# FFN weight preparation: forming two of the Strassen-Winograd weight sums with accumulating DMAs and reusing the raw tile for the others

A Trainium2 kernel in Tile, reviewed for correctness before it was run.

## The reference

~~~python
import math
import jax, jax.numpy as jnp
from jax import lax
import numpy as np
D_MODEL = 1024
BATCH = 1
SEQ = 512
DEPTH = 2
N_META = 16
CHUNK = 128
D_MIX = D_MODEL
RET_HEADS = 4
RET_DK = 128
RET_DV = 128
RET_WIDTH = RET_HEADS * RET_DV
RET_THETA = 10000.0
DIFF_HEADS = 4
DIFF_D = 64
DIFF_DV = 2 * DIFF_D
DIFF_WIDTH = DIFF_HEADS * DIFF_DV
ROPE_THETA = 500000.0
ROPE_DIMS = DIFF_D // 4
D_FF = 2816
EPS = 1e-6
IN_SIZES = (
    RET_HEADS * RET_DK,
    RET_HEADS * RET_DK,
    RET_WIDTH,
    RET_WIDTH,
    DIFF_HEADS * 2 * DIFF_D,
    DIFF_HEADS * 2 * DIFF_D,
    DIFF_WIDTH,
)
D_IN = sum(IN_SIZES)
kernel_name = "hymba_retnet_diffattn_macaron"
def rmsnorm(x, g):
    xf = x.astype(jnp.float32)
    y = xf * lax.rsqrt(jnp.mean(xf * xf, axis=-1, keepdims=True) + EPS)
    return (y * g.astype(jnp.float32)).astype(x.dtype)
def swiglu(x, w_gate, w_up, w_down):
    return (jax.nn.silu(x @ w_gate) * (x @ w_up)) @ w_down
def retention_rotate(x, pos):
    d = x.shape[-1]
    angle = RET_THETA ** (-jnp.linspace(0.0, 1.0, d // 2, dtype=jnp.float32))
    freqs = pos[:, None] * angle[None, :]
    cos = jnp.cos(freqs)[None, :, None, :]
    sin = jnp.sin(freqs)[None, :, None, :]
    x1, x2 = x[..., 0::2], x[..., 1::2]
    out = jnp.stack([x1 * cos - x2 * sin, x1 * sin + x2 * cos], axis=-1)
    return out.reshape(x.shape)
def partial_rope(x, pos):
    r = ROPE_DIMS
    inv = ROPE_THETA ** (-jnp.arange(0, r, 2, dtype=jnp.float32) / r)
    freqs = pos[:, None] * inv[None, :]
    emb = jnp.concatenate([freqs, freqs], axis=-1)
    cos = jnp.cos(emb)[None, :, None, None, :]
    sin = jnp.sin(emb)[None, :, None, None, :]
    xr, xp = x[..., :r], x[..., r:]
    rot = jnp.concatenate([-xr[..., r // 2:], xr[..., :r // 2]], axis=-1)
    return jnp.concatenate([xr * cos + rot * sin, xp], axis=-1)
def retention_group(q, k, v, g, gn_w):
    B, T = q.shape[0], q.shape[1]
    f32 = jnp.float32
    pos = jnp.arange(T, dtype=f32)
    q = retention_rotate(q.reshape(B, T, RET_HEADS, RET_DK).astype(f32), pos)
    k = retention_rotate(k.reshape(B, T, RET_HEADS, RET_DK).astype(f32), pos) * (RET_DK ** -0.5)
    v = v.reshape(B, T, RET_HEADS, RET_DV).astype(f32)
    n_chunks = -(-T // CHUNK)
    pad = n_chunks * CHUNK - T
    def to_chunks(t):
        t = jnp.pad(t, ((0, 0), (pad, 0), (0, 0), (0, 0)))
        return t.reshape(B, n_chunks, CHUNK, t.shape[2], t.shape[3]).transpose(0, 3, 1, 2, 4)
    qc, kc, vc = to_chunks(q), to_chunks(k), to_chunks(v)
    log_gamma = jnp.log(1.0 - 2.0 ** (-5.0 - jnp.arange(RET_HEADS, dtype=f32)))
    idx = jnp.arange(CHUNK, dtype=f32)
    rel = idx[:, None] - idx[None, :]
    decay_intra = jnp.where(rel >= 0, jnp.exp(log_gamma[:, None, None] * jnp.maximum(rel, 0.0)), 0.0)
    k_decay = jnp.exp(log_gamma[:, None] * (CHUNK - 1 - idx)[None, :])
    q_decay = jnp.exp(log_gamma[:, None] * (idx + 1.0)[None, :])
    chunk_decay = jnp.exp(log_gamma * CHUNK)
    scores = jnp.einsum('bhnid,bhnjd->bhnij', qc, kc) * decay_intra[None, :, None]
    o_intra = jnp.einsum('bhnij,bhnje->bhnie', scores, vc)
    chunk_state = jnp.einsum('bhnjd,bhnje,hj->bhnde', kc, vc, k_decay)
    def step(R, s):
        return R * chunk_decay[None, :, None, None] + s, R
    R0 = jnp.zeros((B, RET_HEADS, RET_DK, RET_DV), f32)
    _, R_prev = lax.scan(step, R0, jnp.moveaxis(chunk_state, 2, 0))
    R_prev = jnp.moveaxis(R_prev, 0, 2)
    o_cross = jnp.einsum('bhnid,bhnde,hi->bhnie', qc, R_prev, q_decay)
    o = (o_intra + o_cross).transpose(0, 2, 3, 1, 4).reshape(B, n_chunks * CHUNK, RET_HEADS, RET_DV)[:, pad:]
    mu = jnp.mean(o, axis=-1, keepdims=True)
    var = jnp.mean((o - mu) ** 2, axis=-1, keepdims=True)
    o = ((o - mu) * lax.rsqrt(var + EPS)).reshape(B, T, RET_WIDTH) * gn_w.astype(f32)
    return (jax.nn.silu(g.astype(f32)) * o).astype(g.dtype)
def diff_attention_group(q, k, v, subln_w, lq1, lk1, lq2, lk2, lambda_init):
    B, T = q.shape[0], q.shape[1]
    f32 = jnp.float32
    pos = jnp.arange(T, dtype=f32)
    q = partial_rope(q.reshape(B, T, DIFF_HEADS, 2, DIFF_D).astype(f32), pos)
    k = partial_rope(k.reshape(B, T, DIFF_HEADS, 2, DIFF_D).astype(f32), pos)
    v = v.reshape(B, T, DIFF_HEADS, DIFF_DV).astype(f32)
    lam = (jnp.exp(jnp.sum(lq1.astype(f32) * lk1.astype(f32)))
           - jnp.exp(jnp.sum(lq2.astype(f32) * lk2.astype(f32))) + lambda_init)
    n_blocks = -(-T // CHUNK)
    pad = n_blocks * CHUNK - T
    q = jnp.pad(q, ((0, 0), (pad, 0), (0, 0), (0, 0), (0, 0))).transpose(0, 2, 3, 1, 4)
    k = jnp.pad(k, ((0, 0), (pad, 0), (0, 0), (0, 0), (0, 0))).transpose(0, 2, 3, 1, 4)
    v = jnp.pad(v, ((0, 0), (pad, 0), (0, 0), (0, 0))).transpose(0, 2, 1, 3)
    scale = DIFF_D ** -0.5
    outs = []
    for nb in range(n_blocks):
        n_keys = (nb + 1) * CHUNK
        qb = q[:, :, :, nb * CHUNK:(nb + 1) * CHUNK]
        s = jnp.einsum('bhmid,bhmjd->bhmij', qb, k[:, :, :, :n_keys]) * scale
        qi = nb * CHUNK + jnp.arange(CHUNK)
        kj = jnp.arange(n_keys)
        allowed = (kj[None, :] <= qi[:, None]) & (kj[None, :] >= pad)
        p = jax.nn.softmax(jnp.where(allowed, s, -1e30), axis=-1)
        a = p[:, :, 0] - lam * p[:, :, 1]
        outs.append(jnp.einsum('bhij,bhje->bhie', a, v[:, :, :n_keys]))
    o = jnp.concatenate(outs, axis=2)[:, :, pad:].transpose(0, 2, 1, 3)
    o = o * lax.rsqrt(jnp.mean(o * o, axis=-1, keepdims=True) + EPS) * subln_w.astype(f32)
    o = o * (1.0 - lambda_init)
    return o.reshape(B, T, DIFF_WIDTH).astype(q.dtype)
def setup_inputs(seed: int = 0) -> dict:
    key = jax.random.key(seed)
    ks = jax.random.split(key, 24)
    f32 = jnp.float32
    nrm = lambda k, shape, s: jax.random.normal(k, shape, f32) * s
    gain = lambda k, shape: 1.0 + 0.1 * jax.random.normal(k, shape, f32)
    return {
        "x": jax.random.normal(ks[0], (BATCH, SEQ, D_MODEL), f32),
        "meta_tokens": nrm(ks[1], (N_META, D_MODEL), 1.0),
        "ffn1_norm": gain(ks[2], (DEPTH, D_MODEL)),
        "ffn1_w_gate": nrm(ks[3], (DEPTH, D_MODEL, D_FF), D_MODEL ** -0.5),
        "ffn1_w_up": nrm(ks[4], (DEPTH, D_MODEL, D_FF), D_MODEL ** -0.5),
        "ffn1_w_down": nrm(ks[5], (DEPTH, D_FF, D_MODEL), D_FF ** -0.5),
        "mix_norm": gain(ks[6], (DEPTH, D_MODEL)),
        "w_in": nrm(ks[7], (DEPTH, D_MODEL, D_IN), D_MODEL ** -0.5),
        "ret_gn_w": gain(ks[8], (DEPTH, RET_WIDTH)),
        "diff_subln_w": gain(ks[9], (DEPTH, DIFF_DV)),
        "diff_lambda_q1": nrm(ks[10], (DEPTH, DIFF_D), 0.1),
        "diff_lambda_k1": nrm(ks[11], (DEPTH, DIFF_D), 0.1),
        "diff_lambda_q2": nrm(ks[12], (DEPTH, DIFF_D), 0.1),
        "diff_lambda_k2": nrm(ks[13], (DEPTH, DIFF_D), 0.1),
        "w_out": nrm(ks[14], (DEPTH, D_MIX, D_MODEL), D_MIX ** -0.5),
        "ffn2_norm": gain(ks[15], (DEPTH, D_MODEL)),
        "ffn2_w_gate": nrm(ks[16], (DEPTH, D_MODEL, D_FF), D_MODEL ** -0.5),
        "ffn2_w_up": nrm(ks[17], (DEPTH, D_MODEL, D_FF), D_MODEL ** -0.5),
        "ffn2_w_down": nrm(ks[18], (DEPTH, D_FF, D_MODEL), D_FF ** -0.5),
        "final_norm": gain(ks[19], (D_MODEL,)),
    }
def reference(x, meta_tokens, ffn1_norm, ffn1_w_gate, ffn1_w_up, ffn1_w_down,
              mix_norm, w_in, ret_gn_w, diff_subln_w, diff_lambda_q1, diff_lambda_k1,
              diff_lambda_q2, diff_lambda_k2, w_out, ffn2_norm, ffn2_w_gate,
              ffn2_w_up, ffn2_w_down, final_norm):
    B = x.shape[0]
    meta = jnp.broadcast_to(meta_tokens.astype(x.dtype)[None], (B, N_META, D_MODEL))
    h = jnp.concatenate([meta, x], axis=1)
    offs = np.cumsum((0,) + IN_SIZES)
    for l in range(DEPTH):
        h = h + 0.5 * swiglu(rmsnorm(h, ffn1_norm[l]), ffn1_w_gate[l], ffn1_w_up[l], ffn1_w_down[l])
        proj = rmsnorm(h, mix_norm[l]) @ w_in[l]
        parts = [proj[..., int(offs[i]):int(offs[i + 1])] for i in range(len(IN_SIZES))]
        rq, rk, rv, rg, dq, dk, dv = parts
        lambda_init = 0.8 - 0.6 * math.exp(-0.3 * l)
        y_ret = retention_group(rq, rk, rv, rg, ret_gn_w[l])
        y_diff = diff_attention_group(dq, dk, dv, diff_subln_w[l], diff_lambda_q1[l],
                                      diff_lambda_k1[l], diff_lambda_q2[l], diff_lambda_k2[l],
                                      lambda_init)
        h = h + jnp.concatenate([y_ret, y_diff], axis=-1) @ w_out[l]
        h = h + 0.5 * swiglu(rmsnorm(h, ffn2_norm[l]), ffn2_w_gate[l], ffn2_w_up[l], ffn2_w_down[l])
    h = rmsnorm(h, final_norm)
    return h[:, N_META:]
_drawn_inputs = setup_inputs
def setup_inputs(seed=0):
    import zlib
    import numpy as np
    out = dict(_drawn_inputs(seed))
    spreads = {}
    factors = {}
    for name, (base, spread) in spreads.items():
        noise = np.random.default_rng([zlib.crc32(name.encode()), seed]).standard_normal(out[name].shape)
        drawn = base * np.exp(spread * noise) if base else spread * noise
        out[name] = __import__('jax').numpy.asarray(drawn.astype(out[name].dtype))
    for name, factor in factors.items():
        out[name] = (out[name] * factor).astype(out[name].dtype)
    return out
~~~

## The kernel before

This version passed the check below.

Parts that the change does not touch are left out, as marked.

~~~python
import math
from contextlib import ExitStack
import concourse.bass as bass
import concourse.tile as tile
from concourse import mybir
from concourse._compat import with_exitstack
F32 = mybir.dt.float32
F32R = mybir.dt.float32r
AF = mybir.ActivationFunctionType
ALU = mybir.AluOpType
AX = mybir.AxisListType
D = 1024
T = 528
NM = 16
KD = 8
FF = 2816
KF = 22
DEPTH = 2
EPS = 1e-6
HEADS = 4
LNEXP = "natural_log_exp_and_others"
SILU = "silu_and_others"
FULL = ([(0, 264, 248), (264, 528, 512)], 0, T, 248)
LAST = ([(16, 528, 0)], 16, 512, 0)
LAST_A = ([(16, 272, 0)], 16, 256, 0)
LAST_B = ([(272, 528, 0)], 272, 256, 0)
def down_order(kind, final):
    if kind != "last" or not final:
        md = LAST if kind == "last" else FULL
        return [(m, md) for m in (PAIRED if kind == "pairs" else range(KD))]
    return [(m, LAST) for m in range(KD - 2)] + [(m, p) for p in (LAST_A, LAST_B) for m in (KD - 2, KD - 1)]
FFN_CHUNKS = ((0, 8), (8, 16), (16, 22))
PAIRED = (0, 4, 1, 5, 2, 6, 3, 7)
def ffn_steps():
    for c, (a, b) in enumerate(FFN_CHUNKS):
        for m in range(a + (c > 0), b):
            yield "gu", m
        if b < KF:
            yield "gu", b
        yield "down", (a, b), b == KF
DIFF_N = [16 + 128 * i for i in range(5)]
DIFF_OFF = [sum(DIFF_N[:i]) for i in range(5)]
PAD_OFF = [64 * i * (i + 1) for i in range(5)]
RET_N = [528 - 128 * j for j in range(5)]
RET_OFF = [sum(RET_N[:j]) for j in range(5)]
class Weights:
    def __init__(self, nc, pool, plan, ahead, dma_ahead):
        self.nc, self.pool, self.plan = nc, pool, plan
        self.ahead, self.dma_ahead = ahead, dma_ahead
        self.raw, self.parts = {}, {}
        self.n_dma = self.n_split = self.n_used = 0
        self.extra, self.turn = None, 0
        self.gen, self.hold = None, True
    def raw_tile(self):
        return self.pool.tile([128, 1024], F32, tag="wraw", name="wraw", bufs=RAW_BUFS)
    def start(self):
        srcs, n, kind = self.plan[0]
        self.raw[0] = [self.raw_tile() for _ in srcs]
        self.n_dma = 1
        for t, src in zip(self.raw[0], srcs):
            for c in (slice(0, 512), slice(512, 1024)):
                self.nc.sync.dma_start(out=t[:, c], in_=src[:, c])
                yield
    def advance_dma(self, upto):
        nc = self.nc
        while self.n_dma < min(upto, len(self.plan)):
            srcs, n, kind = self.plan[self.n_dma]
            self.raw[self.n_dma] = [self.raw_tile() for _ in srcs]
            for t, src in zip(self.raw[self.n_dma], srcs):
                nc.sync.dma_start(out=t[:, :n], in_=src)
            self.n_dma += 1
    def parts_tile(self, own):
        pool, tag = self.pool, "w"
        if own and self.extra is not None:
            if self.turn // 3 % 2:
                pool, tag = self.extra, "x"
            self.turn += 1
        return [pool.tile([128, 1024], F32R, tag=tag + p, name=tag + p, bufs=3) for p in ("hi", "lo")]
    def split(self, parts, t, eng=None):
        hi, lo = parts
        self.nc.scalar.activation(out=hi, in_=t, func=AF.Copy)
        (eng or self.nc.vector).tensor_tensor(out=lo, in0=t, in1=hi.bitcast(F32), op=ALU.subtract)
    def sums(self, i):
        nc = self.nc
        self.advance_dma(i + 1)
        top, bot = self.raw.pop(i)
        a11, a12, a21, a22 = (t[:, c] for t in (top, bot) for c in (slice(0, 512), slice(512, 1024)))
        S = self.extra.tile([128, 2048], F32, tag="wsum", name="wsum")
        s2, s3, s1, s4 = (S[:, 512 * k:512 * k + 512] for k in range(4))
        g1 = self.parts_tile(True)
        ops = self.parts[i] = {}
        def put(names, parts):
            for k, name in enumerate(names):
                ops[name] = tuple(p[:, 512 * k:512 * k + 512] for p in parts)
        self.split(g1, top)
        put(("A11", "A12"), g1)
        yield
        nc.vector.tensor_tensor(out=s1, in0=a21, in1=a22, op=ALU.add)
        nc.vector.tensor_tensor(out=s3, in0=a21, in1=a11, op=ALU.add)
        yield
        nc.vector.tensor_tensor(out=s2, in0=s1, in1=a11, op=ALU.add)
        nc.gpsimd.tensor_tensor(out=s4, in0=s2, in1=a12, op=ALU.add)
        yield
        g2 = self.parts_tile(True)
        self.split(g2, S[:, 0:1024])
        put(("S2", "S3"), g2)
        yield
        g4 = [self.extra.tile([128, 512], F32R, tag="y" + p, name="y" + p, bufs=2) for p in ("hi", "lo")]
        self.split(g4, a22)
        put(("A22",), g4)
        yield
        g3 = self.parts_tile(True)
        self.split(g3, S[:, 1024:2048])
        put(("S1", "S4"), g3)
    def advance_split(self, upto):
        nc = self.nc
        while self.n_split < min(upto, len(self.plan)):
            i = self.n_split
            srcs, n, kind = self.plan[i]
            if kind == "pair":
                return
            self.advance_dma(i + 1)
            t, = self.raw.pop(i)
            if kind == "center":
                mu = self.pool.tile([128, 8], F32, tag="wmu", name="wmu", bufs=2)
                v = t.rearrange("p (k c) -> p k c", k=8)
                nc.vector.tensor_reduce(out=mu, in_=v, axis=AX.X, op=ALU.add)
                nc.vector.tensor_scalar(out=mu, in0=mu, scalar1=1.0 / 128, scalar2=None, op0=ALU.mult)
                nc.vector.tensor_tensor(
                    out=v, in0=v, in1=mu.unsqueeze(2).to_broadcast([128, 8, 128]), op=ALU.subtract
                )
            parts = self.parts_tile(kind == "ffn")
            self.split([p[:, :n] for p in parts], t[:, :n], nc.gpsimd if kind == "mix" and i % 2 else None)
            self.parts[i] = parts
            self.n_split += 1
    def step(self):
        if self.gen is not None:
            if next(self.gen, self) is not self:
                return True
            self.gen = None
        i = self.n_split
        if self.hold or i >= len(self.plan) or i > self.n_used + self.ahead:
            return False
        if self.plan[i][2] != "pair":
            self.advance_split(i + 1)
        elif i <= self.n_used + 1:
            self.n_split += 1
            self.gen, self.at = self.sums(i), i
            next(self.gen)
        else:
            return False
        return True
    def ready(self, i):
        while self.n_split <= i or self.gen is not None and self.at == i:
            assert self.step(), (i, self.n_split, self.n_used)
    def take(self):
        i = self.n_used
        if self.plan[i][2] == "pair":
            self.ready(i)
        else:
            self.advance_split(i + 1 + self.ahead)
        self.n_used += 1
        self.advance_dma(i + 1 + self.ahead + self.dma_ahead)
        return self.parts.pop(i)
RAW_BUFS = 4
@with_exitstack
def trunk(ctx, tc, hT, gains, wgu, wd, win, wout, gnw, sublnw, lam, ret_cs, diff_cs, dtab, mask, out):
    nc = tc.nc
    const = ctx.enter_context(tc.tile_pool(name="const", bufs=1))
    psum = ctx.enter_context(tc.tile_pool(name="psum", bufs=2, space=bass.MemoryType.PSUM))
    def stage_kind(l, f):
        return "pairs" if f == 1 and l < DEPTH - 1 else "last" if f == 1 else "mix"
    plan = []
    for l in range(DEPTH):
        for f in range(2):
            if f == 1:
                for name, h in mix_order():
                    plan.append(((win[l, WIN_INDEX[name] + h],), 1024, "center" if name == "rv" else "mix"))
                for m in PAIRED:
                    plan.append(((wout[l, m],), 1024, "mix"))
            for what, *args in ffn_steps():
                if what == "gu":
                    m, = args
                    plan.append(((wgu[l, f, m, 0], wgu[l, f, m, 1]), 1024, "pair"))
                else:
                    (a, b), final = args
                    for m, _ in down_order(stage_kind(l, f), final):
                        plan.append(((wd[l, f, m, :, a * 128:b * 128],), (b - a) * 128, "ffn"))
    W = Weights(nc, const, plan, 2, 2)
    slabs = const.tile([128, KD, T], F32, name="slabs")
    h = [slabs[:, k, :] for k in range(KD)]
    XH = const.tile([128, 4 * 7 * 264], F32R, name="XH")
    XL = const.tile([128, 4 * 7 * 264], F32R, name="XL")
    xh = [XH[:, k * T:(k + 1) * T] for k in range(KD)]
    xl = [XL[:, k * T:(k + 1) * T] for k in range(KD)]
    x_free = KD * T
    ones = const.tile([128, 128], F32R, name="ones")
    ident = const.tile([128, 128], F32, name="ident")
    gain = const.tile([128, 7 * KD], F32, name="gain")
    gn = const.tile([128, DEPTH * HEADS], F32, name="gn")
    sub = const.tile([128, DEPTH], F32, name="sub")
    nlam = const.tile([128, DEPTH], F32, name="nlam")
    acc = const.tile([128, T], F32, name="acc")
    r = const.tile([128, T], F32, name="r")
    sums = []
    tables = {"load": None, "users": []}
    nosync = mybir.DependencyInfo(mybir.DependencyClass.NoSync, mybir.DependencyReason.DATA)
    def act_table(name):
        load = nc.scalar.preload_act_table_set(name)
        for u in tables["users"]:
            tc.add_manual_dep(load.ins, u.ins.name, nosync, reason="table order")
        if tables["load"] is not None:
            tc.add_manual_dep(load.ins, tables["load"].ins.name, nosync, reason="table order")
        tables["load"], tables["users"] = load, []
    def act_fn(**kw):
        i = nc.scalar.activation(**kw)
        tc.add_manual_dep(i.ins, tables["load"].ins.name, nosync, reason="table order")
        tables["users"].append(i)
    def row(pool, tag, dt=F32, bufs=1):
        return pool.tile([128, T], dt, tag=tag, name=tag, bufs=bufs)
    def pair(tag="pa"):
        return psum.tile([128, 1024], F32, tag=tag, name=tag)
    def split3(ps, lhi, llo, rhi, rlo, spans, start, stop):
        seq = [(lhi, rhi), (llo, rhi), (lhi, rlo)]
        for n, (a, b) in enumerate(seq):
            for c0, c1, o in spans:
                nc.tensor.matmul(
                    out=ps[:, o:o + c1 - c0], lhsT=a, rhs=b[:, c0:c1],
                    start=start and n == 0, stop=stop and n == 2,
                )
    def accumulate(ps, mode, srcs, chunk, k0, nk):
        hi, lo = chunk
        for k, (a, b) in enumerate(srcs, k0):
            s = slice(k % 8 * 128, k % 8 * 128 + 128)
            split3(ps, hi[:, s], lo[:, s], a, b, mode[0], k == 0, k == nk - 1)
    def view(ps, mode):
        return ps[:, mode[3]:mode[3] + mode[2]]
    def project(mode, srcs, tag="pm"):
        ps = pair(tag)
        for k in range(0, len(srcs), 8):
            accumulate(ps, mode, srcs[k:k + 8], W.take(), k, len(srcs))
        return view(ps, mode)
    def cols(t, mode):
        return t[:, mode[1]:mode[1] + mode[2]]
    def post_x(m, g, mode):
        gc = gain[:, g * KD + m:g * KD + m + 1]
        hm, a, b = cols(h[m], mode), cols(xh[m], mode), cols(xl[m], mode)
        if g == 3 * DEPTH:
            nc.scalar.activation(out=hm, in_=hm, func=AF.Copy, scale=gc)
            return
        nc.scalar.activation(out=a, in_=hm, func=AF.Copy, scale=gc)
        nc.vector.scalar_tensor_tensor(
            out=b, in0=hm, scalar=gc, in1=a.bitcast(F32), op0=ALU.mult, op1=ALU.subtract
        )
    B_NAMES = ("B11", "B22", "B21", "T1", "T3", "T2", "T4")
    def operand(name, k, w):
        o = (7 * k + B_NAMES.index(name)) * w
        return XH[:, o:o + w], XL[:, o:o + w]
    held = {}
    def post_pair(m, g, mode, pool):
        w = mode[2] // 2
        k = m % 4
        if m < 4:
            held[k] = pool.tile([128, 1056], F32, tag="gu", name="xb", bufs=2)
        xb = held[k]
        hm = cols(h[m], mode)
        o = m // 4 * 2 * w
        nc.scalar.activation(out=xb[:, o:o + 2 * w], in_=hm, func=AF.Copy, scale=gain[:, g * KD + m:g * KD + m + 1])
        def split(first, n, src):
            c = slice((7 * k + first) * w, (7 * k + first + n) * w)
            nc.scalar.activation(out=XH[:, c], in_=src, func=AF.Copy)
            nc.vector.tensor_tensor(out=XL[:, c], in0=src, in1=XH[:, c].bitcast(F32), op=ALU.subtract)
        if m < 4:
            split(0, 1, xb[:, w:2 * w])
            return
        del held[k]
        b22, b21 = xb[:, 2 * w:3 * w], xb[:, 3 * w:4 * w]
        split(1, 2, xb[:, 2 * w:4 * w])
        t = pool.tile([128, 1056], F32, tag="gu", name="xt", bufs=2)
        t1, t2, t4 = (t[:, n * w:n * w + w] for n in (0, 2, 3))
        nc.vector.tensor_tensor(
            out=t[:, 0:2 * w].rearrange("p (a c) -> p a c", a=2), in0=xb[:, w:3 * w].rearrange("p (a c) -> p a c", a=2),
            in1=xb[:, 0:w].unsqueeze(1).to_broadcast([128, 2, w]), op=ALU.subtract,
        )
        nc.vector.scalar_tensor_tensor(out=t2, in0=t1, scalar=-1.0, in1=b22, op0=ALU.mult, op1=ALU.subtract)
        nc.vector.scalar_tensor_tensor(out=t4, in0=t2, scalar=-1.0, in1=b21, op0=ALU.mult, op1=ALU.subtract)
        split(3, 4, t[:, 0:4 * w])
    def post_sq(m, mode, first, end, last=False, pool_squares=False):
        hm, total = cols(h[m], mode), cols(acc, mode)
        apart = last and end
        sq = total if first else cols(row(const, "sq", bufs=2), mode)
        if apart:
            nc.vector.tensor_tensor(out=sq, in0=hm, in1=hm, op=ALU.mult)
        elif pool_squares:
            nc.gpsimd.tensor_tensor(out=sq, in0=hm, in1=hm, op=ALU.mult)
        else:
            nc.scalar.activation(out=sq, in_=hm, func=AF.Square)
        if not first and not apart:
            add = nc.vector if end or pool_squares and m % 2 else nc.gpsimd
            add.tensor_tensor(out=total, in0=total, in1=sq, op=ALU.add)
        if not end:
            return
        srcs = []
        for p, src in enumerate((total, sq) if apart else (total,)):
            parts = [row(const, f"acc{p}{q}", F32R) for q in "hl"]
            hi, lo = (cols(t, mode) for t in parts)
            if p:
                nc.scalar.activation(out=hi, in_=hm, func=AF.Square)
            else:
                nc.scalar.activation(out=hi, in_=src, func=AF.Copy)
            nc.vector.tensor_tensor(out=lo, in0=src, in1=hi.bitcast(F32), op=ALU.subtract)
            srcs += parts
        sums.append(srcs)
    def post_h(m, g, mode, kind, pool=None):
# ... lines 315 to 321 left out
    def col_sum(srcs, mode):
        ps = pair()
        for c0, c1, o in mode[0]:
            for i, src in enumerate(srcs):
                nc.tensor.matmul(
                    out=ps[:, o:o + c1 - c0], lhsT=ones, rhs=src[:, c0:c1], start=i == 0, stop=i == len(srcs) - 1
                )
        return ps[:, mode[3]:mode[3] + mode[2]]
    def rsqrt_into(dst, s, n, mode):
        a, y0 = (cols(row(const, "sq", bufs=2), mode) for _ in range(2))
        nc.vector.tensor_scalar(out=a, in0=s, scalar1=1.0 / n, scalar2=EPS, op0=ALU.mult, op1=ALU.add)
        act_fn(out=y0, in_=a, func=AF.Ln)
        act_fn(out=y0, in_=y0, func=AF.Exp, scale=-0.5)
        nc.vector.tensor_tensor(out=a, in0=a, in1=y0, op=ALU.mult)
        nc.vector.scalar_tensor_tensor(out=a, in0=a, scalar=-0.5, in1=y0, op0=ALU.mult, op1=ALU.mult)
        nc.vector.scalar_tensor_tensor(out=dst, in0=a, scalar=1.5, in1=y0, op0=ALU.add, op1=ALU.mult)
    def norm_end(mode):
        rsqrt_into(cols(r, mode), col_sum(sums.pop(0), mode), D, mode)
    def finish(mode):
        norm_end(mode)
        c0, c1 = mode[1], mode[1] + mode[2]
        for m in range(0, KD, 2):
            for i, eng in enumerate((nc.vector, nc.gpsimd if m in (2, 4) else nc.vector)):
                o = cols(h[m + i], mode)
                eng.tensor_tensor(out=o, in0=o, in1=cols(r, mode), op=ALU.mult)
# ... lines 347 to 349 left out
    PRODUCTS = {
        "P1": ("a", "A11", "B11"), "P6": ("a", "S2", "T2"), "P5": ("a", "S1", "T1"), "P3": ("a", "S4", "B22"),
        "P2": ("b", "A12", "B21"), "P7": ("c", "S3", "T3"), "P4": ("c", "A22", "T4"),
    }
    def ffn(l, f, mode, g_next, kind):
        with tc.tile_pool(name=f"ffn{l}{f}", bufs=1, reuse_waits="tile") as pool:
            W.extra, W.turn, W.hold = pool, 0, False
            rr = cols(r, mode)
            w = mode[2] // 2
            state, hidden = {}, {}
            def copy(src):
                t = pool.tile([128, 264], F32, tag="rc", name="rc", bufs=5)[:, :w]
                nc.scalar.activation(out=t, in_=src, func=AF.Copy)
                return t
            def evacuate(what, m):
                st = state[m]
                if "G" not in st:
                    gu = pool.tile([128, 1056], F32, tag="gu", name="gu", bufs=2)
                    st["G"], st["U"] = gu[:, 0:2 * w], gu[:, 2 * w:4 * w]
                G, U = st["G"], st["U"]
# ... lines 370 to 372 left out
                elif what == "P2":
                    nc.vector.tensor_tensor(out=G[:, w:], in0=b, in1=st["u1"], op=ALU.add)
                elif what == "P6":
                    st["u2"] = copy(a)
                elif what == "P5":
                    u4 = copy(a)
                    nc.vector.tensor_tensor(out=U[:, :w], in0=c, in1=u4, op=ALU.add)
                elif what == "P3":
                    nc.vector.tensor_tensor(out=G[:, :w], in0=a, in1=rr[:, :w], op=ALU.mult)
                    nc.vector.tensor_tensor(out=G[:, w:], in0=G[:, w:], in1=rr[:, w:], op=ALU.mult)
                    act_fn(out=G, in_=G, func=AF.Silu)
                elif what == "P4":
                    nc.vector.tensor_tensor(out=U[:, w:], in0=c, in1=st["u2"], op=ALU.add)
                    nc.vector.scalar_tensor_tensor(
                        out=U, in0=U, scalar=-1.0, in1=G, op0=ALU.mult, op1=ALU.mult
                    )
                    hh, hl = (
                        pool.tile([128, T], F32R, tag=f"h{p}{m % 8}", name=f"h{p}{m % 8}") for p in "hl"
# ... lines 391 to 397 left out
            def product(what, m):
# ... lines 399 to 402 left out
                for k in range(4):
                    xa, xb = operand(xn, k, w)
                    s = slice(k * 128, k * 128 + 128)
                    for n, (p, q) in enumerate(((hi, xa), (lo, xa), (hi, xb))):
                        nc.tensor.matmul(
                            out=out_, lhsT=p[:, s], rhs=q, start=k == 0 and n == 0 and what in ("P1", "P2", "P7"),
                            stop=k == 3 and n == 2, skip_group_check=True,
                        )
                evacuate(what, m)
            def begin(m):
                ac, bb = pair("pm"), pair("pa")
                state[m] = {"w": W.take(), "a": ac[:, 0:w], "c": ac[:, 512:512 + w], "b": bb[:, 0:w]}
            def rounds(seq):
# ... lines 416 to 430 left out
            def down(ab, final):
                c0, c1 = ab
                if final:
                    n = KF - 1
                    rounds((("P5", n), ("P3", n), ("P4", n)))
                    act_table(LNEXP)
                srcs = [hidden.pop(m) for m in range(c0, c1)]
                W.hold = final
                for i, (m, md) in enumerate(down_order(kind, final)):
                    P = project(md, srcs, ("pm", "pa")[i % 2])
                    t1 = cols(pool.tile([128, 1056], F32, tag="gu", name="t1", bufs=2), md)
                    nc.vector.scalar_tensor_tensor(
                        out=t1, in0=P, scalar=0.5, in1=cols(r, md), op0=ALU.mult, op1=ALU.mult
                    )
                    nc.vector.tensor_tensor(out=cols(h[m], md), in0=cols(h[m], md), in1=t1, op=ALU.add)
                    if not final:
                        W.step()
                        continue
                    post_h(m, g_next, md, kind, pool)
                    if g_next == 3 * DEPTH and m == KD - 1:
                        finish(md)
            for what, *args in ffn_steps():
                (gu if what == "gu" else down)(*args)
            W.extra = None
    def mix(l, mode_next):
        with tc.tile_pool(name=f"out{l}", bufs=1, reuse_waits="tile") as pool:
            yh = [pool.tile([128, T], F32R, name=f"yh{k}") for k in range(KD)]
            yl = [pool.tile([128, T], F32R, name=f"yl{k}") for k in range(KD)]
            mix_heads(l, mode_next, yh, yl)
            with tc.tile_pool(name=f"add{l}", bufs=1, reuse_waits="tile") as pool:
                mix_out(l, mode_next, yh, yl, pool)
    def mix_heads(l, mode_next, yh, yl):
        with tc.tile_pool(name=f"mix{l}", bufs=1, reuse_waits="tile") as pool:
# ... lines 464 to 468 left out
            vT = {"dv": pool.tile([128, 640], F32, tag="vT", name="vTd")}
            a_pad = pool.tile([128, 1920], F32, name="a_pad")
            msk = acc
            nc.sync.dma_start(out=msk, in_=mask)
            nc.gpsimd.memset(vT["dv"][:, 0:112], 0.0)
            cs = {}
            def load_cs(kind, src):
                where, tags = (pool, ("cs0", "cs1")) if kind == "d" else (const, ("acc0h", "acc0l"))
                cs[kind] = [row(where, t) for t in tags]
                for i, t in enumerate(cs[kind]):
                    nc.sync.dma_start(out=t, in_=src[i])
            def scale_cs(kind):
                for t in cs[kind]:
                    nc.vector.tensor_tensor(out=t, in0=t, in1=r, op=ALU.mult)
            load_cs("d", diff_cs)
            for ib in range(5):
                nc.gpsimd.memset(a_pad[:, PAD_OFF[ib]:PAD_OFF[ib] + 112], 0.0)
            qk, vv, probs, gate, yn = {}, {}, {}, {}, {}
            dtabs = {}
            swap = pool.tile([128, T], F32, name="swap")
            nc.gpsimd.memset(swap, 0.0)
            qm = mode_next
            q0 = qm[1]
            def evac_rope(kind, hd, ps):
                ret = kind[0] == "r"
                md = FULL if kind[1] == "k" else qm
                c, s = (cols(t, md) for t in cs[kind[0]])
                a, b = row(pool, "ra", bufs=2), row(pool, "rb")
                A, B = cols(a, md), cols(b, md)
                if ret:
# ... lines 499 to 509 left out
                nc.vector.tensor_tensor(out=A, in0=ps, in1=c, op=ALU.mult)
                if not ret:
                    nc.gpsimd.tensor_tensor(out=B, in0=sw, in1=s, op=ALU.mult)
                nc.vector.tensor_tensor(out=A, in0=A, in1=B, op=ALU.add)
                isk = kind[1] == "k"
                n = 640 if isk else T
                hi, lo = (pool.tile([128, n], F32R, tag=kind[1] + p, name=kind[1] + p, bufs=2) for p in "hl")
                if ret and isk:
                    nc.gpsimd.memset(hi[:, T:640].bitcast(F32), 0.0)
                    nc.gpsimd.memset(lo[:, T:640].bitcast(F32), 0.0)
                H, L = cols(hi, md), cols(lo, md)
                nc.scalar.activation(out=H, in_=A, func=AF.Copy)
                nc.gpsimd.tensor_tensor(out=L, in0=A, in1=H.bitcast(F32), op=ALU.subtract)
                qk[kind, hd] = (hi, lo)
            def evac_v(kind, hd, ps):
                dst = vT[kind][:, 0:T] if kind == "rv" else vT[kind][:, 112:640]
                nc.vector.tensor_tensor(out=dst, in0=ps, in1=r, op=ALU.mult)
            def v_tokens(kind, hd):
                v = vT[kind]
                ps = pair()
                for j in range(5):
                    nc.tensor.transpose(ps[:, j * 128:(j + 1) * 128], v[:, j * 128:(j + 1) * 128], ident)
# ... lines 532 to 535 left out
            def scores(out_, pairs, lc, rc, after=None):
                for n, (a, b) in enumerate(pairs):
                    mm = nc.tensor.matmul(
                        out=out_, lhsT=a[:, lc:lc + 128], rhs=b[:, rc[0]:rc[1]],
                        start=n == 0, stop=n == len(pairs) - 1,
                    )
                    if n == 0 and after is not None:
                        tc.add_manual_dep(mm.ins, after.ins.name, nosync, reason="one group at a time in a bank")
# ... lines 544 to 546 left out
            def diff_scores(hd, mp):
                lp = slice(64 * mp, 64 * mp + 64)
                (qh, ql), (kh, kl) = ([t[lp] for t in qk[n, hd]] for n in ("dq", "dk"))
                A, B = pair(), pair()
                last = {}
                where = {4: A[:, 248:776], 3: B[:, 0:400], 0: B[:, 400:416], 2: B[:, 512:784], 1: B[:, 784:928]}
                for ib in blocks_i:
                    lc = 16 + 128 * (ib - 1) if ib else 0
                    o = where[ib]
                    parts = ((0, 264), (264, 528)) if ib == 4 else ((0, DIFF_N[ib]),)
                    for c0, c1 in parts:
                        last[ib] = scores(
                            o[:, c0:c1], ((qh, kh), (ql, kh), (qh, kl)), lc, (c0, c1), last.get({0: 3, 1: 2}.get(ib))
                        )
                if mp == 0:
                    s = pool.tile([128, 1360], F32, tag="p0", name="p0")
# ... lines 563 to 565 left out
                mx = pool.tile([128, 5], F32, tag="mx", name="mx", bufs=3)
                ls = pool.tile([128, 5], F32, tag="ls", name="ls", bufs=4)
                for ib in blocks_i:
                    n = DIFF_N[ib]
                    nc.vector.tensor_tensor_reduce(
                        out=reg[ib], in0=where[ib],
                        in1=msk[:, T - n:T] if ib else msk[:, 400:416], scale=1.0, scalar=-3e38,
                        op0=ALU.add, op1=ALU.max, accum_out=mx[:, ib:ib + 1],
                    )
                mx, ls = mx[:, i0:], ls[:, i0:]
# ... lines 576 to 582 left out
            def diff_scale(hd, mp):
                reg, ls = probs[hd, mp]
                nc.vector.reciprocal(out=ls, in_=ls)
                if mp == 1:
                    nc.vector.tensor_scalar(
                        out=ls, in0=ls, scalar1=nlam[:, l:l + 1], scalar2=None, op0=ALU.mult
                    )
                    reg0 = probs.pop((hd, 0))[0]
                    probs.pop((hd, 1))
                for ib in sorted(blocks_i):
                    lc = ls[:, ib - i0:ib - i0 + 1]
                    if mp == 0:
                        nc.scalar.activation(out=reg[ib], in_=reg[ib], func=AF.Copy, scale=lc)
                    else:
                        nc.vector.scalar_tensor_tensor(
                            out=reg[ib], in0=reg[ib], scalar=lc, in1=reg0[ib],
                            op0=ALU.mult, op1=ALU.add,
                        )
            turn_banks = (
# ... lines 602 to 606 left out
            def diff_turn(hd, half):
# ... lines 608 to 610 left out
                P = pair()
                banks = turn_banks[2 * half:2 * half + 2]
                for i, (blocks, off, n) in enumerate(banks):
                    ps = P[:, 512 * i:512 * i + 512]
                    for jb, ib, c in blocks:
                        if ib not in blocks_i:
                            continue
                        a = PAD_OFF[ib] + 128 * jb
# ... lines 619 to 629 left out
            def pv(kind, hd):
                th, tl = probs.pop(hd) if kind == "dv" else probs.pop(("r", hd))
                vh, vl = vv.pop((kind, hd))
                o = pair()
                if kind == "dv":
                    base = 240
# ... lines 636 to 647 left out
                for g in groups:
                    seq = [(jb, i, c, n, a, b) for jb, i, c, n in g for a, b in ((vh, th), (vl, th), (vh, tl))]
                    for x, (jb, i, c, n, a, b) in enumerate(seq):
                        nc.tensor.matmul(
                            out=o[:, base + i:base + i + n], lhsT=a[:, jb * 128:(jb + 1) * 128],
                            rhs=b[:, c:c + n], start=x == 0, stop=x == len(seq) - 1,
                        )
                o = o[:, base + q0:base + T]
                osb, sqh, sql = row(pool, "osb", bufs=2), row(pool, "sqh", F32R), row(pool, "sql", F32R)
                ov, hv, lv, sq = (cols(t, qm) for t in (osb, sqh, sql, row(pool, "ro")))
                eng = nc.vector if (kind, hd) == ("rv", HEADS - 1) else nc.gpsimd
                nc.scalar.activation(out=ov, in_=o, func=AF.Copy)
                nc.scalar.activation(out=hv, in_=o, func=AF.Square)
# ... lines 661 to 667 left out
            def head_norm(kind, hd):
                o, sqh, sql = vv.pop((kind, hd, "o"))
                ro = cols(row(pool, "ro"), qm)
                rsqrt_into(ro, col_sum((sqh, sql), qm), 128, qm)
# ... lines 672 to 678 left out
                if kind == "dv":
                    out_split(4 + hd, y, nc.gpsimd)
            def ret_scores(hd):
                (qh, ql), (kh, kl) = qk["rq", hd], qk["rk", hd]
                Dh = dtabs.pop(hd)
                A, B = pair(), pair()
                last = {}
# ... lines 686 to 689 left out
                s = pool.tile([128, 1360], F32, tag="p0", name="sr")
# ... lines 691 to 713 left out
            def gates():
# ... lines 715 to 717 left out
                for hd in range(HEADS):
                    y = cols(row(pool, "ra", bufs=2), qm)
                    nc.vector.tensor_tensor(out=y, in0=yn[hd], in1=gate[hd], op=ALU.mult)
                    out_split(hd, y, nc.vector)
# ... lines 722 to 726 left out
            def proj(name, hd):
                ps = project(qm if name in ("dq", "rq", "rg") else FULL, xs, "pa" if len(first) == 2 else "pm")
                first.append(name)
                if len(first) == 1:
                    norm_end(FULL)
                    scale_cs("d")
# ... lines 733 to 748 left out
            for hd in range(HEADS):
# ... lines 750 to 765 left out
                else:
                    vT["rv"] = pool.tile([128, 640], F32, tag="vT", name="vTr")
                    nc.gpsimd.memset(vT["rv"][:, T:640], 0.0)
                    proj("rv", 0)
                    ret_scores(0)
# ... lines 771 to 791 left out
    def mix_out(l, mode_next, yh, yl, pool):
# ... lines 793 to 795 left out
        for m in range(3):
            early.append((pair("pa" if m == 2 else "pm"), W.take()))
            accumulate(early[m][0], mode_next, ys[:4], early[m][1], 0, KD)
        for i, m in enumerate(PAIRED):
# ... lines 800 to 804 left out
            nc.vector.tensor_tensor(
                out=cols(h[m], mode_next), in0=cols(h[m], mode_next), in1=ps, op=ALU.add
            )
            post_h(m, 3 * l + 2, mode_next, kind, pool)
    def lambdas():
        with tc.tile_pool(name="lam", bufs=1) as pool:
            lv = pool.tile([128, DEPTH, 2, 2, 64], F32, name="lv")
            pr = pool.tile([128, DEPTH, 2, 64], F32, name="pr")
            sm = pool.tile([128, DEPTH, 2], F32, name="sm")
            nc.sync.dma_start(out=lv, in_=lam.partition_broadcast(128))
            nc.vector.tensor_tensor(out=pr, in0=lv[:, :, :, 0, :], in1=lv[:, :, :, 1, :], op=ALU.mult)
            nc.vector.tensor_reduce(out=sm, in_=pr, axis=AX.X, op=ALU.add)
            act_fn(out=sm, in_=sm, func=AF.Exp)
            for l in range(DEPTH):
                lam_init = 0.8 - 0.6 * math.exp(-0.3 * l)
                nc.vector.scalar_tensor_tensor(
                    out=nlam[:, l:l + 1], in0=sm[:, l, 1:2], scalar=-lam_init, in1=sm[:, l, 0:1],
                    op0=ALU.add, op1=ALU.subtract,
                )
                nc.vector.tensor_scalar(
# ... lines 825 to 834 left out
    nc.sync.dma_start(out=sub, in_=sublnw)
    nc.gpsimd.memset(ones.bitcast(F32), 1.0)
    nc.gpsimd.memset(ident, 1.0)
    nc.gpsimd.affine_select(
        out=ident, in_=ident, pattern=[[-1, 128]], compare_op=ALU.is_equal, fill=0.0, base=0,
        channel_multiplier=1,
    )
    act_table(LNEXP)
    with tc.tile_pool(name="first", bufs=1, reuse_waits="tile") as pool:
# ... lines 844 to 854 left out
WIN_INDEX = {"rq": 0, "rk": 4, "rv": 8, "rg": 12, "dq": 16, "dk": 20, "dv": 24}
# ... lines 856 to 895 left out
def kernel(**inputs):
# ... lines 897 to 900 left out
    def slabs(w):
        L, K, M = w.shape
# ... lines 903 to 927 left out
    for name, v in ins.items():
        v = np.ascontiguousarray(v)
        arrays[f"in_{name}"] = v
        args.append(nc.dram_tensor(f"in_{name}", v.shape, mybir.dt.from_np(v.dtype), kind="ExternalInput").ap())
    args.append(nc.dram_tensor("out_y", (KD, 128, 512), F32, kind="ExternalOutput").ap())
# ... lines 933 to 938 left out
~~~

## The change

The change takes two of the four block additions per gate/up weight pair off VectorE. `load_sums` copies A21 into both halves of a `wadd` tile from the ScalarE queue, then adds A11 and A22 from DRAM with accumulating DMAs on the GpSimd queue, which gives S3 and S1. The next pair's sums are started one pair ahead, in a tag with two buffers. S2 and S4 are written over the raw top tile, so SBUF use does not grow.

~~~diff
--- before.py
+++ after.py
@@ -46,9 +46,9 @@
 class Weights:
     def __init__(self, nc, pool, plan, ahead, dma_ahead):
         self.nc, self.pool, self.plan = nc, pool, plan
         self.ahead, self.dma_ahead = ahead, dma_ahead
-        self.raw, self.parts = {}, {}
+        self.raw, self.parts, self.summed = {}, {}, {}
         self.n_dma = self.n_split = self.n_used = 0
         self.extra, self.turn = None, 0
         self.gen, self.hold = None, True
     def raw_tile(self):
@@ -79,40 +79,50 @@
     def split(self, parts, t, eng=None):
         hi, lo = parts
         self.nc.scalar.activation(out=hi, in_=t, func=AF.Copy)
         (eng or self.nc.vector).tensor_tensor(out=lo, in0=t, in1=hi.bitcast(F32), op=ALU.subtract)
+    def load_sums(self, i):
+        top, bot = self.plan[i][0]
+        S = self.summed[i] = self.extra.tile([128, 1024], F32, tag="wadd", name="wadd", bufs=2)
+        for o in (0, 512):
+            self.nc.scalar.dma_start(out=S[:, o:o + 512], in_=bot[:, 0:512])
+        for o, src in ((0, top[:, 0:512]), (512, bot[:, 512:1024])):
+            self.nc.gpsimd.dma_start(out=S[:, o:o + 512], in_=src, accum_op=ALU.add)
     def sums(self, i):
         nc = self.nc
         self.advance_dma(i + 1)
         top, bot = self.raw.pop(i)
+        if i not in self.summed:
+            self.load_sums(i)
+        if i not in self.summed:
+            self.load_sums(i)
+        S = self.summed.pop(i)
+        if i + 1 < len(self.plan) and self.plan[i + 1][2] == "pair":
+            self.load_sums(i + 1)
         a11, a12, a21, a22 = (t[:, c] for t in (top, bot) for c in (slice(0, 512), slice(512, 1024)))
-        S = self.extra.tile([128, 2048], F32, tag="wsum", name="wsum")
-        s2, s3, s1, s4 = (S[:, 512 * k:512 * k + 512] for k in range(4))
+        s3, s1, s2, s4 = (t[:, 512 * k:512 * k + 512] for t in (S, top) for k in range(2))
         g1 = self.parts_tile(True)
         ops = self.parts[i] = {}
         def put(names, parts):
             for k, name in enumerate(names):
                 ops[name] = tuple(p[:, 512 * k:512 * k + 512] for p in parts)
         self.split(g1, top)
         put(("A11", "A12"), g1)
         yield
-        nc.vector.tensor_tensor(out=s1, in0=a21, in1=a22, op=ALU.add)
-        nc.vector.tensor_tensor(out=s3, in0=a21, in1=a11, op=ALU.add)
-        yield
         nc.vector.tensor_tensor(out=s2, in0=s1, in1=a11, op=ALU.add)
         nc.gpsimd.tensor_tensor(out=s4, in0=s2, in1=a12, op=ALU.add)
         yield
         g2 = self.parts_tile(True)
-        self.split(g2, S[:, 0:1024])
-        put(("S2", "S3"), g2)
+        self.split(g2, top)
+        put(("S2", "S4"), g2)
         yield
         g4 = [self.extra.tile([128, 512], F32R, tag="y" + p, name="y" + p, bufs=2) for p in ("hi", "lo")]
         self.split(g4, a22)
         put(("A22",), g4)
         yield
         g3 = self.parts_tile(True)
-        self.split(g3, S[:, 1024:2048])
-        put(("S1", "S4"), g3)
+        self.split(g3, S)
+        put(("S3", "S1"), g3)
     def advance_split(self, upto):
         nc = self.nc
         while self.n_split < min(upto, len(self.plan)):
             i = self.n_split
~~~

## The check

The check is the build for the chip, then a run in the instruction-level simulator with its race detector on. The run must end, and the outputs must be finite and agree with the reference within bounds. The ways it can end:

A. it passes
B. a data race: two accesses to the same memory (SBUF, PSUM or DRAM) that nothing orders, a PSUM bank conflict among them
C. a semaphore race: a wait that different increments can meet, or an increment or clear that is not ordered with a wait and can change what the wait sees
D. deadlock or hang: instructions wait on each other for ever, whether the build finds the cycle, the simulator stops, or the run times out
E. NaN or inf turns up in an output or on the way
F. wrong values: finite, but they differ from the reference by more than the check allows
G. a read of memory that was never written or still holds another tile's data, or an access out of bounds
H. the build refuses the kernel: no space, an operand or instruction that the hardware rules do not allow, or a check of the builder such as low-precision accumulation
I. the chip stops the program with an error

## The review, before the run

**Values and layout.** Both halves of S receive `bot[:, 0:512]` (A21). Half 0 adds `top[:, 0:512]`, giving A21+A11 = S3. Half 1 adds `bot[:, 512:1024]`, giving A21+A22 = S1. The unpacking `s3, s1, s2, s4 = (... for t in (S, top) for k in range(2))` agrees. So do `put(("S2", "S4"), g2)` on `top` and `put(("S3", "S1"), g3)` on `S`. These are the same single fp32 additions as before, with no cast.

**In-place writes.** s2 overwrites a11 elementwise, and s4 overwrites a12. The A11/A12 split reads `top` earlier in program order, so Tile adds the WAR waits. Nothing reads a11 or a12 afterwards, because S3 now comes from DRAM. s4 on GpSimd reads s2 from VectorE, which is a tracked RAW.

**DMA ordering.** The Trainium skill's DMA page says an accumulating DMA reads its destination and must wait for earlier writers. The plain and accumulating DMAs name the same slice of the same Tile tile, so the WAW is tracked through the completion semaphore. The two accumulates touch disjoint halves. Every byte is written before it is read, and VectorE waits for the accumulate before reading s1.

**Slots of `wadd`.** `sums(i)` holds S(i) and starts S(i+1), which needs S(i-1) free. `step` finishes one generator before it starts the next, so S(i-1)'s last reader, its g3 split, comes earlier. Two buffers suffice.

**Chunk edges.** Pairs run 0–8, 9–16 and 17–21, with `ffn` entries between. The prefetch stops where `plan[i + 1][2]` is not "pair", so no S outlives its FFN pool. Pairs 0, 9 and 17 load on demand. The repeated `if i not in self.summed` is dead the second time.

**Operand regrouping.** S4 now shares g2 with S2, so g2 lives until P3, which for pairs 8 and 16 runs in the next `gu`.
- Pair 8 uses turns 24–26, all in `w`. Across the downs it now pins g2 and g3 instead of g3 alone.
- Downs 30–32 pass through the one free `w` slot. Then g2(9) takes it, and g3(9) waits for P5(8) or P3(8).
- Neither product needs anything from pair 9's g3. `rc` needs about four of its five slots.
- At the second edge, `x` has one free slot for 59, 63–65 and g3(17).

No cycle appears. Look-ahead splits that wait for matmuls coded later already existed with `ahead=2`.

**Stepping.** There is one fewer yield. `ready` drains the generator, and after exhaustion `step` can start entry i+1, because i+1 <= n_used+1.

**Engine rules.** The skill's DMA page allows accumulation only from the GpSimd queue, and that is where it is issued. Both sides are fp32. Plain copies from ScalarE are legal.

**SBUF size and SWDGE scratch: least trusted.** `wadd` takes 2×4096 bytes, exactly what `wsum` took.
- The `const` pool comes to about 135,300 bytes.
- The FFN pool comes to 24,576 + 8,192 + 8,192 + 8,448 + 5,280 + 33,792 = 88,480 bytes.
- Together that is about 223,800 of 229,376.

The skill's SBUF page puts usable space near 208 KiB (212,992 bytes) once the 16 KiB descriptor scratch is reserved. The earlier kernel passed, so the unseen construction code must leave a scratch of at most about 5.6 KB. Every earlier DMA that is visible uses `nc.sync`, and these are the first visible DMAs on the GpSimd queue. A zero scratch could make the build refuse them. A few KB should hold the descriptors for each [128, 512] transfer. No shown line settles this. The staged, prefetching form of the code suggests the accumulate path was usable.

Chances: A 52%, B 4%, C 2%, D 6%, E 1%, F 3%, G 2%, H 28%, I 2%.

Forecast: A

## The result

The version passed the check. It also gave the right result on a Trainium2 chip.

## An earlier try

An earlier version of this change deadlocked:

~~~text
DeadlockException: Deadlock detected!
Tile acc1h_18104 (needed by I-18105, InstDMACopy from kernel.py::733) is waiting for a slot of tag 'acc1h' (without tag= or offset=, a tile's tag is its name) of pool 'const' (bufs=1); all of that tag's slots are held by acc1h_16551.
Tile acc1l_18351 (needed by I-18352, InstDMACopy from kernel.py::733) is waiting for a slot of tag 'acc1l' (without tag= or offset=, a tile's tag is its name) of pool 'const' (bufs=1); all of that tag's slots are held by acc1l_17858.
Tile wraw_11984 (needed by I-11991, InstDMACopy from kernel.py::72) is waiting for a slot of tag 'wraw' (without tag= or offset=, a tile's tag is its name) of pool 'const' (bufs=4); all of that tag's slots are held by wraw_11863, wraw_11922, wraw_11923, wraw_11983.
Tile wadd_12041 (needed by I-12042, InstDMACopy from kernel.py::89) is waiting for a slot of tag 'wadd' (without tag= or offset=, a tile's tag is its name) of pool 'ffn01' (bufs=2); all of that tag's slots are held by wadd_11924, wadd_11985.
[cut]
~~~

From that version to this one:

~~~diff
--- before.py
+++ after.py
@@ -60,48 +60,50 @@
         for t, src in zip(self.raw[0], srcs):
             for c in (slice(0, 512), slice(512, 1024)):
                 self.nc.sync.dma_start(out=t[:, c], in_=src[:, c])
                 yield
     def advance_dma(self, upto):
         nc = self.nc
         while self.n_dma < min(upto, len(self.plan)):
             srcs, n, kind = self.plan[self.n_dma]
             self.raw[self.n_dma] = [self.raw_tile() for _ in srcs]
-            if kind == "pair" and self.extra is not None:
-                self.load_sums(self.n_dma)
             for t, src in zip(self.raw[self.n_dma], srcs):
                 nc.sync.dma_start(out=t[:, :n], in_=src)
             self.n_dma += 1
     def parts_tile(self, own):
         pool, tag = self.pool, "w"
         if own and self.extra is not None:
             if self.turn // 3 % 2:
                 pool, tag = self.extra, "x"
             self.turn += 1
         return [pool.tile([128, 1024], F32R, tag=tag + p, name=tag + p, bufs=3) for p in ("hi", "lo")]
     def split(self, parts, t, eng=None):
         hi, lo = parts
         self.nc.scalar.activation(out=hi, in_=t, func=AF.Copy)
         (eng or self.nc.vector).tensor_tensor(out=lo, in0=t, in1=hi.bitcast(F32), op=ALU.subtract)
     def load_sums(self, i):
         top, bot = self.plan[i][0]
         S = self.summed[i] = self.extra.tile([128, 1024], F32, tag="wadd", name="wadd", bufs=2)
         for o in (0, 512):
-            self.nc.sync.dma_start(out=S[:, o:o + 512], in_=bot[:, 0:512])
+            self.nc.scalar.dma_start(out=S[:, o:o + 512], in_=bot[:, 0:512])
         for o, src in ((0, top[:, 0:512]), (512, bot[:, 512:1024])):
             self.nc.gpsimd.dma_start(out=S[:, o:o + 512], in_=src, accum_op=ALU.add)
     def sums(self, i):
         nc = self.nc
         self.advance_dma(i + 1)
         top, bot = self.raw.pop(i)
         if i not in self.summed:
             self.load_sums(i)
+        if i not in self.summed:
+            self.load_sums(i)
         S = self.summed.pop(i)
+        if i + 1 < len(self.plan) and self.plan[i + 1][2] == "pair":
+            self.load_sums(i + 1)
         a11, a12, a21, a22 = (t[:, c] for t in (top, bot) for c in (slice(0, 512), slice(512, 1024)))
         s3, s1, s2, s4 = (t[:, 512 * k:512 * k + 512] for t in (S, top) for k in range(2))
         g1 = self.parts_tile(True)
         ops = self.parts[i] = {}
         def put(names, parts):
             for k, name in enumerate(names):
                 ops[name] = tuple(p[:, 512 * k:512 * k + 512] for p in parts)
         self.split(g1, top)
         put(("A11", "A12"), g1)
~~~

## Which parts matter

Each of these was run through the same check:

- the change without its part at lines 87 to 89 (from `a11, a12, a21, a22 = (t[:, c] for t in (top, bot) for c in (slice(0, 5`) of the kernel before: was refused by the build ("AssertionError: activation free size mismatch: AP[0] has 1024 elements per partition, AP[1] has 2048 elements per partition /   line 159, in ready: assert self.step(), (i, self.n_split, self.n_used) /   line 142, in step: if next(self.gen, self) is not self:")

## Why

**The earlier try points at one risk: where the prefetch is coded.** In it, `load_sums(self.n_dma)` sat in `advance_dma`. `take` runs that function up to `i + 1 + self.ahead + self.dma_ahead`, so the last entry fetched lies four past the one being taken. `wadd` has two buffers.

In the report, the holders `wadd_11924` and `wadd_11985` have lower numbers than the waiter `wadd_12041`, so they come first in code. A `wadd` slot is freed by the last split in `sums`. For a tile filled ahead, that split is coded after the fill, and here possibly after the waiter's fill too. Such a wait on later code is harmless only if that later code can run.

One possible structural reason that it could not run is the border after `ffn01`. There the plan goes straight from the final down entries to the next layer's pairs, while `self.extra` is still `ffn01`'s pool. Sums for the next FFN would then sit in a pool that is about to close. The stuck pool is `ffn01`, which fits. The report is cut and the full cycle is not printed, so this remains an inference.

**What the passing version does instead.** `load_sums` is called only from `sums`, at most one pair ahead:

- `if i + 1 < len(self.plan) and self.plan[i + 1][2] == "pair":` stops the prefetch at the last pair before each run of downs, and therefore at the end of an FFN.
- `W.hold = final` makes `step` return False in the final downs once no generator is running, and in the printed loop of `down` the call of `W.step()` stands under `if not final:`, so that loop does not make it in the final downs. `advance_split` also returns on a pair. No `sums` of the next FFN can start until `W.extra, W.turn, W.hold = pool, 0, False`.
- At the start of `sums(i)` only S(i) and S(i+1) are wanted. S(i-1) was last read by `self.split(g3, S)` in a generator that had already finished in code order.

**DMA onto DMA.** The A21 copies go through the ScalarE queue and the accumulates through GpSimd. Queue order cannot order them. Tile's dependency on the slices `S[:, o:o + 512]` does, and the race detector found nothing. Writing this without tracked tiles or a wait could lose A21 or an addend (not run).

**In-place sums.** `s2` and `s4` overwrite `top`. This is safe because `self.split(g1, top)` is coded first, S3 no longer reads a11 from SBUF, and `s4` reads a12 in the same instruction that replaces it. Moving the sums above the g1 split would corrupt A11 and A12 (not run).

**Names against layout.** `top` now holds S2 then S4, and `S` holds S3 then S1. The two `put` calls match. Keeping the old pairs of names would give finite wrong values (not run).

**The left-out part.** With the old `wsum` lines kept, S has 2048 columns, and `self.split(g3, S)` meets a 1024-column output: "AP[0] has 1024 elements per partition, AP[1] has 2048 elements per partition". That shows the parts belong together. It says nothing about prefetch or queues.

**Not settled.** Between the two tries, the prefetch moved and the plain copies changed from the sync to the ScalarE queue. No run separates the two. The second `if i not in self.summed` is dead code. The SBUF margin was not printed, but the build accepted the kernel with the GpSimd accumulates.

## On a chip

On a chip the accumulate must see the landed A21 bytes, and the skill's DMA page names the earlier DMA's completion semaphore as the thing to wait for. The reported chip run gave the right result, so no lost addend showed there; the ordering itself rests on Tile's tracked dependency, not on that run. Whether the change is faster is not shown by anything here.

## The review in hindsight

The forecast was right. On deadlock it rested on counting `wadd` slots ("Two buffers suffice"), on the plan test that stops the prefetch at a chunk edge, and on tracing the regrouped operands' slots.

There is one real gap. "so no S outlives its FFN pool" was argued from the plan test alone. That test covers the prefetch of pair i+1, but not what keeps `sums` of the next FFN from starting while `ffn01`'s pool is still `self.extra`. `W.hold = final` and the check of `self.hold` in `step` close that, and the review did not cite them. One of the tiles stuck in the earlier try, `wadd_12041`, belongs to that very pool.

The 28% on a build refusal came from the unseen descriptor scratch. The build accepted the accumulating DMAs.

## What to carry to other kernels

When a prefetch fills a tile from a pool with few slots, count how many entries ahead it is coded and compare that with `bufs`. Also check that the consumer runs in the same pool's lifetime. A lookahead that suits one buffer may not suit another: here a reach of four entries past the one being taken met two `wadd` slots and the build found a deadlock, while a reach of one pair, with the plain copies also moved to another queue, passed. For an accumulating DMA, find what makes it wait for the copy it adds onto, because the queue it is issued from does not.
